# A change to a kernel

A Trainium2 kernel in raw Bass. Each change is traced through the code before it is run; then its result is given, and at the end why.

## The inputs

From the reference program:

~~~python
D_MODEL = 2048
BATCH = 1
SEQ = 128
DEPTH = 2
DEC_BATCH = 1
DEC_SEQ = 256
PAST_LEN = 128
GRID_W = 64
HEAD_DIM = 128
A_Q_HEADS = 8
A_KV_HEADS = 2
B_HEADS = 8
A_WIDTH = A_Q_HEADS * HEAD_DIM
A_KV_WIDTH = A_KV_HEADS * HEAD_DIM
B_WIDTH = B_HEADS * HEAD_DIM
L0_WIDTH = A_WIDTH + B_WIDTH
L0_IN = A_WIDTH + 2 * A_KV_WIDTH + 3 * B_WIDTH + L0_WIDTH
NA_WIN_H = 8
NA_WIN_W = 16
MLA_HEADS = 16
Q_LORA = 512
KV_LORA = 512
QK_NOPE = 128
QK_ROPE = 64
V_DIM = 128
L1_WIDTH = MLA_HEADS * V_DIM
L1_IN = Q_LORA + KV_LORA + QK_ROPE + L1_WIDTH
Q_BLOCK = 128
ROPE_THETA = 10000.0
EPS = 1e-6
NEG_INF = -1e30
kernel_name = 'hybrid_diffusion_prefix_step'
_drawn_inputs = setup_inputs
def setup_inputs(seed: int = 0) -> dict:
    key = jax.random.key(seed)
    ks = jax.random.split(key, 28)
    f32 = jnp.float32
    def nrm(k, shape, scale=1.0):
        return jax.random.normal(k, shape, f32) * scale
    def gain(k, n):
        return 1.0 + 0.05 * jax.random.normal(k, (n,), f32)
    D = D_MODEL
    return {
        'x_prompt': nrm(ks[0], (BATCH, SEQ, D)),
        'x_sample': nrm(ks[1], (DEC_BATCH, DEC_SEQ, D)),
        'cache_l0_a_k': nrm(ks[2], (DEC_BATCH, PAST_LEN, A_KV_HEADS, HEAD_DIM)),
        'cache_l0_a_v': nrm(ks[3], (DEC_BATCH, PAST_LEN, A_KV_HEADS, HEAD_DIM)),
        'cache_l0_b_k': nrm(ks[4], (DEC_BATCH, PAST_LEN, B_HEADS, HEAD_DIM)),
        'cache_l0_b_v': nrm(ks[5], (DEC_BATCH, PAST_LEN, B_HEADS, HEAD_DIM)),
        'cache_l1_ckv': nrm(ks[6], (DEC_BATCH, PAST_LEN, KV_LORA)),
        'cache_l1_krope': nrm(ks[7], (DEC_BATCH, PAST_LEN, QK_ROPE)),
        'c': nrm(ks[8], (DEC_BATCH, D)),
        'c_ctx': nrm(ks[9], (D,)),
        'l0_norm': gain(ks[10], D),
        'l0_ada_w': nrm(ks[11], (D, 3 * D), 0.5 * D ** -0.5),
        'l0_ada_b': nrm(ks[12], (3 * D,), 0.02),
        'l0_w_in': nrm(ks[13], (D, L0_IN), D ** -0.5),
        'l0_q_norm': gain(ks[14], HEAD_DIM),
        'l0_k_norm': gain(ks[15], HEAD_DIM),
        'l0_rpb': nrm(ks[16], (B_HEADS, 2 * NA_WIN_H - 1, 2 * NA_WIN_W - 1), 0.2),
        'l0_w_out': nrm(ks[17], (L0_WIDTH, D), L0_WIDTH ** -0.5),
        'l1_norm': gain(ks[18], D),
        'l1_ada_w': nrm(ks[19], (D, 3 * D), 0.5 * D ** -0.5),
        'l1_ada_b': nrm(ks[20], (3 * D,), 0.02),
        'l1_w_in': nrm(ks[21], (D, L1_IN), D ** -0.5),
        'l1_q_a_norm': gain(ks[22], Q_LORA),
        'l1_w_q_b': nrm(ks[23], (Q_LORA, MLA_HEADS * (QK_NOPE + QK_ROPE)), Q_LORA ** -0.5),
        'l1_kv_a_norm': gain(ks[24], KV_LORA),
        'l1_w_kv_b': nrm(ks[25], (KV_LORA, MLA_HEADS * (QK_NOPE + V_DIM)), KV_LORA ** -0.5),
        'l1_w_out': nrm(ks[26], (L1_WIDTH, D), L1_WIDTH ** -0.5),
        'final_norm': gain(ks[27], D),
    }
def setup_inputs(seed=0):
    import zlib
    import numpy as np
    out = dict(_drawn_inputs(seed))
    spreads = {}
    factors = {'cache_l0_a_k': 8.0,
     'cache_l0_a_v': 8.0,
     'cache_l0_b_k': 38.88,
     'cache_l0_b_v': 32.144,
     'cache_l1_ckv': 5.829,
     'cache_l1_krope': 8.0,
     'l0_q_norm': 8.0,
     'l0_rpb': 64.0,
     'l1_q_a_norm': 8.0,
     'l1_w_q_b': 2.676}
    for name, (base, spread) in spreads.items():
        noise = np.random.default_rng([zlib.crc32(name.encode()), seed]).standard_normal(out[name].shape)
        drawn = base * np.exp(spread * noise) if base else spread * noise
        out[name] = __import__('jax').numpy.asarray(drawn.astype(out[name].dtype))
    for name, factor in factors.items():
        out[name] = (out[name] * factor).astype(out[name].dtype)
    return out
~~~

## The kernel

This version passes the check below. Parts that the changes do not touch are left out, as marked.

~~~python
from contextlib import ExitStack
import numpy as np
import concourse.bass as bass
from concourse import mybir
F32 = mybir.dt.float32
F32R = mybir.dt.float32r
ALU = mybir.AluOpType
ACT = mybir.ActivationFunctionType
X = mybir.AxisListType.X
P = 128
D = 2048
KT = D // P
CH = 512
NT = 3
TOK = NT * P
# ... lines 16 to 22 left out
OWN = P + BESIDE
NEAR = P + OWN
SLOT = 1024
SPC = KT * CH // SLOT
KPS = SLOT // CH
# ... lines 28 to 34 stand in the diff
HALVES = 2 * KT
EPS = 1e-6
SC0 = HEAD ** -0.5
SC1 = (HEAD + ROPE) ** -0.5
GROUP = 4
# ... lines 40 to 43 left out
N_A, N_B, N_OUT, N_GATE, N_H = 2, 2, D // CH, D // CH, 4
# ... lines 45 to 52 left out
W_QL = W_O0 + N_OUT * SPC
W_KR = W_QL + 2 * SPC
W_G = W_KR + 1
W_R = W_G + N_GATE * SPC
# ... lines 57 to 65 left out
M_QL = M_O0 + N_OUT * NT
M_KR = M_QL + 2 * NT
M_G = M_KR + 1
M_R = M_G + N_GATE * NT
# ... lines 70 to 72 left out
T_A_PER = 1 + GROUP + UNITS
T_B_PER = 2 * GROUP + UNITS
T_H_PER = UNITS
T_M = 1
T_A = T_M + SLICES
# ... lines 78 to 83 stand in the diff
X_X1 = X_MOD1 + 2
X_KROW = X_X1 + NT * QUADS
X_QN = X_KROW + 1
X_CKV = X_QN + 4
X_KR = X_CKV + 4
# ... lines 89 to 95 left out
RES_0, ROWS_0 = 1, 1
# ... lines 97 to 100 left out
MM_H = MM_G + 2 * (N_GATE + 2)
# ... lines 102 to 116 left out
        self.before = Pair(index - 1) if index > 0 else None
# ... lines 118 to 121 left out
        self.eng, self.sem, self.k = eng, sem, 0
# ... lines 123 to 129 left out
def build(nc, t_in, t_out):
    ctx = ExitStack()
    with ctx:
# ... lines 133 to 139 left out
        def sem(name):
            return ctx.enter_context(nc.semaphore(name))
# ... lines 142 to 146 left out
        act_f = sb("act_f", [P, KT, TOK], F32, at=lo_at)
# ... lines 148 to 173 left out
        v4 = sb("v4", [P, 4, CH])
        prob = sb("prob", [P, 3, 3 * P])
        probT = sb("probT", [P, 2, 3 * P])
        rows = sb("rows", [P, 6, CH])
        bias_at = top[0]
        bias_room = sb("bias_room", [P, 4, CH])
        bias = sb("bias", [P, GROUP, 2, OWN], at=bias_at)
# ... lines 181 to 199 left out
        mod = sb("mod", [P, 2, 2, KT])
# ... lines 201 to 205 left out
        late_acc = sb("late_acc", [P, 2, CH], F32, at=late_at)
        bias_acc = sb("bias_acc", [P, 2, 2, CH], F32, at=bias_at)
        halves = ada.rearrange("p r (g n) -> p r g n", g=2)
        early_of = [[rows[:, 0:2, :], u[:, 0:2, D - CH:D]], [halves[:, 0], halves[:, 1]],
                    [halves[:, 2], halves[:, 3]], [halves[:, 2], halves[:, 3]]]
# ... lines 211 to 218 stand in the diff
        nmax = sb("nmax", [P, 4]); rsum = sb("rsum", [P, 4]); rinv = sb("rinv", [P, 4])
        assert top[0] <= nc.sbuf_usable_end, top[0] - nc.sbuf_usable_end
        stage = [st[:, 0], st[:, 1]]
        stage_flat = st[:, :, :, :].rearrange("p a t n -> p (a t n)")
# ... lines 223 to 226 left out
        S = [bank("scores0"), bank("scores1")]
        TB = bank("turned")
        OB = bank("attended")
        BX = [S[0], S[1], TB, OB]
        PAIR_BANKS = G + [AD]
        QB = [S[0], S[1], OB]
        raw_in = [sem(f"raw_in{i}") for i in range(RAW_RING)]
        ada_in = [sem(f"ada_in{i}") for i in range(ADA_PAIRS)]
        hi_ready = sem("hi_ready")
        batch_hi = sem("batch_hi"); batch_low = sem("batch_low")
        lo_ready = sem("lo_ready")
# ... lines 238 to 244 stand in the diff
        rows_free = sem("rows_free")
        slice_copied = sem("slice_copied")
        rows_zero = sem("rows_zero")
        x0_done = sem("x0_done"); x0_free = [sem("x0_free_even"), sem("x0_free_odd")]
# ... lines 249 to 251 left out
        x_done = sem("x_done"); x_free = sem("x_free")
# ... lines 253 to 279 left out
        sums_in_b = [{j: KT + n for n, j in enumerate(j for j in range(2, 23) if j % 4 != 1)},
                     {j: 2 * KT + 4 + n
                      for n, j in enumerate((2, 3, 4, 5, 6, 7, 8, 9, 11, 13, 15, 16, 18, 19, 20, 22))}]
        sums_in_units = {n: 2 * KT + (n - 2) // 2 for n in range(2, 10)}
        sums_in_out = {SPC * i + j: 3 * KT + 4 + 6 * (i - 1) + n
                       for i, places in ((1, (0, 1, 2, 4, 5, 6)), (2, (0, 1, 2, 4, 5)))
                       for n, j in enumerate(places)}
        sums_in_out = {at: v + 1 for at, v in sums_in_out.items()}
        sums_in_out[UNITS // NT] = 3 * KT + 4
        V_MOVED = [None, None, 3 * KT - 2, 3 * KT + 4]
        sums_at = [W_A + i * 2 * SPC + j for i in range(N_A) for j in (5, 6, 8, 9, 11, 12, 13, 15)]
        sums_at += [W_B + j for j in sums_in_b[0]] + [W_B + 3 * SPC + j for j in (2, 3, 5, 6)]
        sums_at += [W_B + 4 * SPC + j for j in sums_in_b[1]]
# ... lines 293 to 300 stand in the diff
                return w_hi_ql[:, w - W_QL, :]
            return w_hi[:, w % HI_RING, :]
        def hi_free(w):
            if W_QL <= w < W_QL + LAST:
                return 0
            return w + 1 - HI_RING - (LAST if W_QL + LAST <= w < W_QL + 2 * LAST else 0)
# ... lines 307 to 310 left out
        def pair_bank(index, c):
            return PAIR_BANKS[((N_GATE + 2) * NT + PAIR_PRODUCTS * index + c) % 4]
        def rope_rows(index):
            return (act_h if index < 4 else act_f)[:, EARLY + index % 4, :]
        def bank_of(x):
# ... lines 316 to 318 left out
            return BX[x % 4]
# ... lines 320 to 327 left out
        def _(sp):
            def load_w(w):
                need(sp, w_used, w + 1 - RAW_RING)
                r = w % RAW_RING
                sp.dma_start(w_raw[:, r, :], t_in["w_all"][w])\
                    .then_inc(raw_in[r], 16)
            def load_ada(q):
                need(sp, ada_used, 2 * (q + 1 - ADA_PAIRS))
                sp.dma_start(ada_pair[q % ADA_PAIRS], t_in["ada_first"][q]).then_inc(ada_in[q % ADA_PAIRS], 16)
            sp.dma_start(vec[:], t_in["vectors"]).then_inc(vec_in, 16)
            sp.dma_start(u[:, 0, :], t_in["x_prompt"][0]).then_inc(x_in[0], 16)
            for t in range(2):
                sp.dma_start(u[:, 1 + t, :], t_in["x_sample"][0, t * P:(t + 1) * P, :])\
# ... lines 341 to 349 left out
            load_w(W_A - 1)
            def load_visit(q):
                for i in range(VISIT):
                    p = VISIT * q + i
# ... lines 354 to 364 stand in the diff
                at = (third - 2) * HALVES + 2 * (v % KT) + half
                sp.dma_start(v_ring[:, v % V_RING, :], t_in["ada_all"][at]).then_inc(v_in[v % V_RING], 16)
            def load_gate_sum(v):
                need(sp, gv_used, v + 1 - V_RING)
                at = 3 * HALVES + 2 * (KT - V_GATE + v % V_GATE) + v // V_GATE
                sp.dma_start(gate_ring[:, v % V_RING, :], t_in["ada_all"][at]).then_inc(gv_in[v % V_RING], 16)
            for w in range(W_A, W_A + 2):
                load_w(w)
            sp.wait_ge(ada_used, 2 * HALVES)
# ... lines 374 to 377 left out
            for w in range(W_A + 2, W_END):
                load_w(w)
                slot = w - RAW_RING
                if slot in in_order[:-1]:
                    load_visit(visits[in_order[in_order.index(slot) + 1]])
                for v in range(V_RING, V_END):
                    if sums_at[v - V_RING] == slot:
# ... lines 385 to 394 stand in the diff
                for v in range(V_RING, 2 * V_GATE):
                    if gate_sums_at[v - V_RING] == slot:
                        load_gate_sum(v)
            for t in range(NT):
                out = t_out["y_prompt"][0] if t == 0 else t_out["y_sample"][0, (t - 1) * P:t * P, :]
                if t < NT - 1:
                    sp.wait_ge(y_left, t + 1)
                    sp.dma_start(out[:, 0:Y_CUT], u[:, t, 0:Y_CUT]).then_inc(y_out, 16)
                sp.wait_ge(y_right, 2 * t + 2)
                sp.dma_start(out[:, Y_CUT:D], u[:, t, Y_CUT:D]).then_inc(y_out, 16)
            sp.wait_ge(y_out, 96)
        @block.tensor
        def _(pe):
            def product(out, pairs):
                last = None
                for n, ((ahi, alo), (bhi, blo)) in enumerate(pairs):
# ... lines 411 to 419 left out
            def chunk_slot(w, j, m, made=None, banks=G, depth=NT, tiles=range(NT)):
# ... lines 421 to 424 left out
                for t in tiles:
# ... lines 426 to 428 left out
                    rows_t = slice(t * P, (t + 1) * P)
                    for kk in range(KPS):
                        k = KPS * j + kk
                        first, end = (k == 0), (k == KT - 1)
                        ahi, alo = act_hi[:, k, rows_t], act_lo[:, k, rows_t]
                        pe.matmul(bank_[:], alo, whi[:, kk], start=first, stop=False)
# ... lines 435 to 440 left out
            def slot_tile(w, j, t):
                need(pe, lo_ready, w + 1)
                rows_t = slice(t * P, (t + 1) * P)
                whi, wlo = split_views(w, KPS)
                for kk in range(KPS):
                    k = KPS * j + kk
                    ahi, alo = act_hi[:, k, rows_t], act_lo[:, k, rows_t]
# ... lines 448 to 460 left out
                        last.then_inc(mm_done, 1)
            def turn_batch(b):
                t, q = BATCHES[b]
                pe.wait_ge(xn_ready, (NT if q < QUADS - 1 else 2 * NT) + t + 1)
# ... lines 465 to 471 stand in the diff
                        if j != 1:
                            pe.wait_ge(batch_low, 2 * t + (1 if j == 0 else 2))
                        last = slot_tile(W_QL + j, j, t)
                        if t == NT - 1:
# ... lines 476 to 481 left out
                for j in range(LAST, SPC):
                    if j in (4, 6):
                        pe.wait_ge(batch_low, 9 if j == 4 else 12)
                    chunk_slot(W_QL + j, j, M_QL)
# ... lines 486 to 490 left out
            def ada_visit(slot):
                if slot not in visits:
                    return
                q = visits[slot]
                if q == 0:
                    need(pe, rows_free, ROWS_0)
                    need(pe, slice_copied, SLICES)
                for i in range(VISIT):
# ... lines 499 to 501 left out
                    for gg in range(2):
                        g = 2 * half + gg
                        last = pe.matmul(AD[32 * g:32 * g + 32, :], silu_c[:, k, :],
                                         p_ring[:, p % P_RING, gg * CH:(gg + 1) * CH], start=(k == 0),
# ... lines 506 to 512 stand in the diff
                    last = pe.matmul(AD[32 * g:32 * g + 32, :], silu_c[:, k, :], spare[2 * k + g // 2][:, g % 2],
                                     start=(k == 0), stop=(k == SHARED - 1), tile_position=(0, 32 * g))
                if k == SHARED - 1:
                    last.then_inc(spare_used, 1)
# ... lines 517 to 523 left out
            def third_sums(n):
                pe.wait_ge(column_set, 1)
                pe.wait_ge(v_used, 2 * KT * (n + 1))
                need(pe, rows_free, ROWS_0 + 1 + n)
# ... lines 528 to 531 left out
            def gate_sums():
                pe.wait_ge(gv_used, 2 * V_GATE)
                pe.wait_ge(x_free, X_QN)
# ... lines 535 to 538 left out
            def ada_slice(e, visits):
                for v in visits:
                    if v == 0:
                        need(pe, slice_copied, e)
                    for half in range(2):
                        at = SPC * e + 2 * v + half
                        landed(pe, ada_in, at // 2)
                        slot = ada_pair[at // 2 % ADA_PAIRS][:, at % 2 * SLOT:(at % 2 + 1) * SLOT]
# ... lines 547 to 553 left out
            def gather_slice(e):
                need(pe, slice_copied, e + 1)
                need(pe, t_free, T_M + e)
                turn(TB, [rows[:, e % 2, b * P:(b + 1) * P] for b in range(4)]).then_inc(t_done, 1)
# ... lines 558 to 567 left out
            def turn_out(x, parts, width=P, height=P):
                need(pe, x_free, x + 1 - len(BX))
                turn(bank_of(x), parts, width, height).then_inc(x_done, 1)
# ... lines 571 to 688 left out
            for i in range(N_B):
                w0, m = W_B + i * 4 * SPC, (M_B + i * 4 * NT)
                tau, n0 = (T_B + i * T_B_PER), (N_UB + i * UNITS)
                for j in range(3 * SPC):
                    if j == 3 * SPC - 1:
                        need(pe, t_free, tau + 2 * GROUP)
                        if i == N_B - 1:
                            pe.wait_ge(x_free, X_U0 + EARLY)
# ... lines 697 to 736 left out
            for i in range(N_OUT - 1):
                for j in range(SPC if i < N_OUT - 2 else SPC - LAST):
# ... lines 739 to 741 left out
                    if i == N_OUT - 2 and j == 2:
                        pe.wait_ge(rows_free, ROWS_0 + 3)
                        for which in range(2):
                            turn_out((X_MOD1 + which), [rows[:, 3 + which, b * P:(b + 1) * P] for b in range(4)])
            last_slots(W_QL, {SPC - 3: [0], SPC - 2: [1]})
            first_latent_chunk()
            for j in range(SPC):
                chunk_slot((W_QL + SPC + j), j, (M_QL + NT))
            w = W_KR
            pe.wait_ge(rows_free, ROWS_0 + 4)
# ... lines 752 to 760 left out
            last.then_inc(w_used, 1)
            for i in range(N_GATE - 1):
                for j in range(SPC):
                    chunk_slot(W_G + i * SPC + j, j, M_G + i * NT, banks=gate_banks(i), depth=4)
# ... lines 765 to 771 stand in the diff
            pe.wait_ge(kvn_ready, 2)
            pe.wait_ge(lc_in, 32)
            for j in range(SPC):
                chunk_slot(W_G + (N_GATE - 1) * SPC + j, j, M_G + (N_GATE - 1) * NT,
                           banks=gate_banks(N_GATE - 1), depth=4)
                if j < 4:
                    turn_out((X_QN + j), token_blocks(stage[0], j * P))
                else:
                    k = j - 4
                    turn_out((X_CKV + k), [v4[:, kt, k * P:(k + 1) * P] for kt in range(4)])
                if j == SPC - 1:
                    turn_out(X_KR, [krows[:, kt, :, :].rearrange("p s d -> p (s d)") for kt in range(4)])
            def rope_chunk(c):
                m, banks = M_R + c * NT, gate_banks(N_GATE + c)
                if c == 0:
                    pe.wait_ge(x_free, X_CKV)
                for j in range(R_SLOTS):
# ... lines 789 to 791 left out
                    for t in range(NT):
                        if j == 0:
                            pe.wait_ge(evac, m + t + 1 - 4)
                        rows_t = slice(t * P, (t + 1) * P)
                        for kk in range(KPS):
                            k = KPS * j + kk
                            pe.matmul(banks[t][:], qn_lo[:, k, rows_t], whi[:, kk], start=(k == 0), stop=False)
                            pe.matmul(banks[t][:], qn_hi[:, k, rows_t], wlo[:, kk], start=False, stop=False)
                            last = pe.matmul(banks[t][:], qn_hi[:, k, rows_t], whi[:, kk], start=False,
# ... lines 801 to 804 left out
            def turn_rope(index):
# ... lines 806 to 808 left out
                if index == 0:
                    pe.wait_ge(x_free, X_R)
                turn_out(X_R + index, token_blocks(stage[c], index % 4 * P))
            def pair_product(g, c):
# ... lines 813 to 816 left out
                if c == 2 and g.before is None:
                    pe.wait_ge(x_free, X_KR)
                pe.wait_ge(evac, g.m + c + 1 - 4)
                bank_ = pair_bank(g.index, c)
                if c == 4 and g.index >= 2:
                    pe.wait_ge(x_free, X_U1 + 2 * (g.index - 2) + 1)
                if c == 0 and g.index >= 3:
                    pe.wait_ge(x_free, X_U1 + 2 * (g.index - 3) + 2)
# ... lines 825 to 831 left out
                else:
                    for n in range(2):
                        kt = 2 * (c - 4) + n
                        rows_t = slice(kt * P, (kt + 1) * P)
# ... lines 836 to 839 left out
            def score_pair(g, t):
# ... lines 841 to 844 left out
                rows_t = slice(t * P, (t + 1) * P)
# ... lines 846 to 862 left out
            def pair_attention(g, following):
                for t in range(NT):
# ... lines 865 to 877 left out
                    if following is None:
                        if t == 0:
                            pe.wait_ge(x_free, X_U1 + EARLY)
# ... lines 881 to 902 left out
            pe.wait_ge(x_free, X_U1)
# ... lines 904 to 915 left out
        def _(act):
            copy = lambda out, in_, scale=1.0: act.activation(out, in_, ACT.Copy, scale=scale)
# ... lines 918 to 925 left out
                    .then_inc(hi_ready, 1)
            def act_high(k):
                act.wait_ge(h_ready, k + 1)
                copy(act_hi[:, k, :], act_f[:, k, :]).then_inc(hhi, 1)
# ... lines 930 to 941 stand in the diff
            def turned_high(x, out, width):
                need(act, x_done, x + 1)
                copy(out, bank_of(x)[:, 0:width]).then_inc(xhi, 1)
            def tile_done(m, w, t):
# ... lines 946 to 949 left out
            def evacuate(m, w, outs, scale=1.0, banks=G):
                for t, out in enumerate(outs):
                    tile_done(m, w, t)
                    copy(out, banks[t][:], scale).then_inc(evac, 1)
            def evacuate_gate(m, w, col, tiles=range(NT), banks=G):
                for t in tiles:
                    tile_done(m, w, t)
                    copy(u[:, t, col:col + CH], banks[t][:], 0.5)
                    act.activation(stage[1][:, t, :], banks[t][:], ACT.Tanh, scale=0.5).then_inc(evac, 1)
            def exponent(n, t, full=3 * P):
# ... lines 960 to 963 left out
                act.activation(prob[:, n % 3, 0:width], S[n % 2][:, 0:width], ACT.Exp,
                               bias=nmax[:, n % 4:n % 4 + 1],
                               accum_out=rsum[:, n % 4:n % 4 + 1]).then_inc(p_ready, 1)
            def copy_turned(tau, out, cols, scale=1.0):
                need(act, t_done, tau + 1)
                copy(out, TB[:, 0:cols], scale).then_inc(t_free, 1)
# ... lines 970 to 973 left out
            def square_sums(rows_, sizes, at, width, before):
                for t, tile in enumerate(sizes):
# ... lines 976 to 979 left out
            act.dma_start(ident[:], t_in["ident"]).then_inc(ident_in, 16)
            act.wait_ge(vec_in, 16)
            act.activation(half_tanh[:], vecT[:, 0:2, :], ACT.Tanh, scale=0.5).then_inc(tanh_ready, 1)
# ... lines 983 to 987 left out
            def copy_slice(e):
                act.wait_ge(ada_used, SPC * (e + 1))
                need(act, t_done, T_M + e - 1)
                copy(rows[:, e % 2, :], AD[:]).then_inc(slice_copied, 1)
            def token_copies(tiles):
                for k in tiles:
                    act.wait_ge(x0_done, k + 1)
                    copy(act_f[:, k, :], QB[k % len(QB)][:, 0:TOK]).then_inc(x0_free[1], 1)
# ... lines 996 to 1021 left out
            for i in range(N_A):
                m, tau, n0 = (M_A + i * (2 * NT)), (T_A + i * T_A_PER), (N_UA + i * UNITS)
                for j in range(SPC):
# ... lines 1025 to 1032 left out
                    if j == 1:
# ... lines 1034 to 1037 left out
                        copy(k_group, v4[:, :, slice(i * HEAD, i * HEAD + HEAD)]).then_inc(group_copied, 1)
# ... lines 1039 to 1065 left out
            for i in range(N_B):
# ... lines 1067 to 1092 left out
                if i == N_B - 1:
                    act.wait_ge(rows_free, ROWS_0 + 2)
# ... lines 1095 to 1169 left out
            for t in range(NT):
                act.wait_ge(evac, M_QL + 1 + t)
# ... lines 1172 to 1176 left out
            for t in range(NT):
                act.wait_ge(evac, M_QL + NT + 1 + t)
# ... lines 1179 to 1181 left out
            for i in range(N_GATE):
                for j in range(SPC if i < N_GATE - 1 else SPC - 1):
                    if i == N_GATE - 1:
                        if j == 0:
                            act.wait_ge(rows_free, ROWS_0 + 5)
# ... lines 1187 to 1199 left out
            act.wait_ge(gate_done, (N_A + N_B + N_GATE) * NT)
# ... lines 1201 to 1207 left out
            def rope_copy(index):
                act.wait_ge(x_done, X_R + index + 1)
                copy(rope_rows(index), bank_of(X_R + index)[:, 0:TOK]).then_inc(x_free, 1)
# ... lines 1211 to 1272 left out
        def _(dve):
# ... lines 1274 to 1283 left out
            def modulate(k):
                for v, cols in ((0, slice(0, P)), (1, slice(P, TOK))):
                    last = dve.tensor_scalar(act_f[:, k, cols], act_f[:, k, cols], mod[:, 1, v, k:k + 1],
                                             mod[:, 0, v, k:k + 1], ALU.mult, ALU.add)
                last.then_inc(h_ready, 1)
            def act_low(k):
# ... lines 1290 to 1295 stand in the diff
                dve.wait_ge(batch_hi, b + 1)
                dve.tensor_tensor(act_lo[at], act_f[at], act_hi[at].bitcast(F32), ALU.subtract)\
                    .then_inc(batch_low, 1)
            def token_copies(tiles):
                for k in tiles:
                    dve.wait_ge(x0_done, k + 1)
                    dve.tensor_copy(act_f[:, k, :], QB[k % len(QB)][:, 0:TOK]).then_inc(x0_free[0], 1)
            def modulation(first, third, gain):
                for which in range(2):
                    x = first + which
                    dve.wait_ge(x_done, x + 1)
                    for v in range(2):
                        part = BX[x % 4][:].rearrange("p (j g q) -> p q g j", j=4, g=4)[:, v]
                        out = mod[:, which, v, :].rearrange("p (g j) -> p g j", g=4)
                        if which == 0:
                            ins = dve.tensor_copy(out, part)
                        else:
                            ins = dve.scalar_tensor_tensor(
                                out=out, in0=part, scalar=1.0,
                                in1=vecT[:, gain, :].rearrange("p (g j) -> p g j", g=4),
                                op0=ALU.add, op1=ALU.mult)
                        if v == 0:
                            own.add(ins)
                    ins.then_inc(x_free, 1)
                dve.wait_ge(x_free, first + 2)
                own.sync()
            def modulation_slice(e):
                need(dve, t_done, T_M + e + 1)
                at = slice(KPS * e, KPS * (e + 1))
                out = mod[:, :, :, at]
# ... lines 1326 to 1331 left out
                own.add(dve.tensor_tensor(mod[:, 1, :, at], mod[:, 1, :, at],
                                          spread(vecT[:, 2, at], [[0, 2], [1, KPS]]), ALU.mult))
                own.sync()
            def add_rows(third_at, used, count):
# ... lines 1336 to 1338 left out
                dve.tensor_tensor(rows_at, AD[:], rows_at, ALU.add).then_inc(rows_free, 1)
            def add_sums(third_at, part, bank_, count):
                dve.wait_ge(summed, count)
                rows_at = rows[part, third_at, :]
                dve.tensor_tensor(rows_at, bank_[part, :], rows_at, ALU.add).then_inc(rows_free, 1)
# ... lines 1344 to 1351 left out
            def part_product(at, v):
                part, k = at // KT, at % KT
                slot = v_ring[:, at % V_RING, :].rearrange("p (g n) -> p g n", g=2)
# ... lines 1355 to 1385 left out
            def token_sum(t, squares):
# ... lines 1387 to 1390 left out
                dve.tensor_scalar(ms[:, t:t + 1], total, 1.0 / D, EPS, ALU.mult, ALU.add).then_inc(ms_ready, 1)
            def last_residual(t, m, w_end):
                if t < NT - 1:
                    dve.wait_ge(mm_done, finished(m) + t + 1)
                else:
                    dve.wait_ge(w_used, w_end)
                dve.tensor_tensor(stage[0][:, t, :], G[t][:], gate_bc[:, min(t, 1), D - CH:D], ALU.mult)\
                    .then_inc(evac, 1)
                dve.wait_ge(evac, m + t + 1)
                dve.tensor_tensor(u[:, t, D - CH:D], stage[0][:, t, :], stage[1][:, t, :],
                                  ALU.add).then_inc(res_done, 1)
# ... lines 1402 to 1446 left out
            def output(n, t, col):
# ... lines 1448 to 1452 left out
                dve.scalar_tensor_tensor(out=at, in0=OB[:, n % 4 * P:(n % 4 + 1) * P],
                                         scalar=rinv[:, n % 4:n % 4 + 1], in1=at,
                                         op0=ALU.mult, op1=ALU.mult).then_inc(o_done, 1)
            def finish_gate(m, gates, col, tiles=range(NT)):
                for t in tiles:
                    need(dve, evac, m + t + 1)
                    at = u[:, t, col:col + CH]
                    dve.scalar_tensor_tensor(out=at, in0=stage[1][:, t, :], scalar=1.0, in1=at,
                                             op0=ALU.add, op1=ALU.mult).then_inc(gate_done, 1)
                need(dve, gate_done, gates + tiles[-1] + 1)
            def turned_low(x, hi, out, width, high_at):
                dve.wait_ge(xhi, high_at + 1)
                dve.tensor_tensor(out, bank_of(x)[:, 0:width], hi.bitcast(F32), ALU.subtract)\
                    .then_inc(x_free, 1)
# ... lines 1467 to 1503 left out
            for first, counts in ((N_UA, (s_done, mx_ready, p_ready, pv_done, o_done)),
                                  (T_M, (t_done, t_free)), (RES_0, (res_done,)),
                                  (ROWS_0, (rows_free,))):
                for count in counts:
                    dve.memset(begun[:, columns:columns + 1], 0.0).then_inc(count, first)
# ... lines 1509 to 1515 left out
            dve.tensor_scalar(silu_c[:, :, 0:2].rearrange("p k v -> p v k"), half_tanh[:], 0.5, None,
                              ALU.mult).then_inc(silu_ready, 1)
# ... lines 1518 to 1550 left out
            for i in range(N_A):
                m, tau, n0 = (M_A + i * (2 * NT)), (T_A + i * T_A_PER), (N_UA + i * UNITS)
                for j in range(SPC):
# ... lines 1554 to 1558 left out
                    if j == 1:
# ... lines 1560 to 1568 left out
                        dve.tensor_tensor(x[0], x[0], r[0], ALU.mult).then_inc(qn_ready, 1)
                    if j == 2:
                        turn_halves(x[1], GROUP, HEAD, cos0[:, 0, :])
                        dve.tensor_tensor(x[1], x[1], r[1], ALU.mult).then_inc(qn_ready, 1)
                    if j == 3:
# ... lines 1574 to 1576 left out
                        dve.tensor_tensor(x[2], x[2], r[2], ALU.mult).then_inc(qn_ready, 1)
# ... lines 1578 to 1649 left out
            for j in range(SPC - 2):
                split_lo(W_QL - SPC + j + 2)
# ... lines 1652 to 1658 left out
            def normalise_token(t, cols, stored):
                dve.wait_ge(rstd_ready, POW_X1 + t + 1)
                dve.wait_ge(*stored)
                dve.tensor_scalar(u[:, t, cols], u[:, t, cols], rstd[:, t:t + 1], None, ALU.mult)\
                    .then_inc(xn_ready, 1)
            first, rest = slice(0, D - CH), slice(D - CH, D)
            split_lo(W_QL)
            last_residual(0, M_QL - NT, W_QL)
            split_lo(W_QL + 1)
            trunk_sum(0)
# ... lines 1669 to 1694 stand in the diff
                    gate_products(W_QL + c * SPC + j)
                    if c == 0 and j == 4:
                        add_rows(5, spare_used, 1)
            split_lo(W_G + 1)
            dve.wait_ge(ss_ready, SS_LAT)
            dve.wait_ge(gain_in, 32)
            mean_squares(2 * NT, 1.0 / CH)
            split_lo(W_G + 2)
            dve.wait_ge(rstd_ready, POW_LAT + 1)
            for t in range(NT):
                x = stage[0][:, t, :]
                dve.scalar_tensor_tensor(out=x, in0=x, scalar=rstd[:, t:t + 1], in1=gain_ql[:],
                                         op0=ALU.mult, op1=ALU.mult).then_inc(qn_ready, 1)
            split_lo(W_G + 3)
            for t in range(NT):
                x = v4[:, KEY_TILE[t], :]
                own.add(dve.scalar_tensor_tensor(out=x, in0=x, scalar=rstd[:, NT + t:NT + t + 1],
                                                 in1=gain_kv[:], op0=ALU.mult, op1=ALU.mult))
            split_lo(W_G + 4)
            dve.wait_ge(x_done, X_KROW + 1)
            dve.wait_ge(late_in, 3 * 16)
            place = BX[X_KROW % 4]
            sides = place[:, 0:TOK].rearrange("p (t s d) -> p t s d", t=NT, s=2)
# ... lines 1718 to 1721 left out
            dve.tensor_tensor(krows[:, 2:4, 0, :], krows[:, 2:4, 0, :], sides[:, 1:3, 1, :], ALU.add)\
                .then_inc(x_free, 1)
            dve.wait_ge(x_free, X_KROW + 1)
# ... lines 1725 to 1727 left out
            dve.wait_ge(lc_in, 32)
            own.add(dve.tensor_copy(krows[:, :, 1, :], krows[:, :, 0, :]))
            own.sync()
            dve.memset(ms[:, 15:16], 1.0).then_inc(kvn_ready, 1)
            for i in range(N_GATE - 1):
# ... lines 1733 to 1739 stand in the diff
            for j in range(SPC):
                if j < 4:
                    turned_low(X_QN + j, qn_hi[:, j, :], qn_lo[:, j, :], TOK, XH_QN + j)
                else:
                    turned_low(X_CKV + j - 4, ckv_hi[:, j - 4, :], ckv_lo[:, j - 4, :], KEYS, XH_CKV + j - 4)
                split_lo(W_G + done * SPC + j + 2)
            dve.wait_ge(x_done, X_KR + 1)
            dve.tensor_copy(krT[:], BX[X_KR % 4][:]).then_inc(x_free, 1)
# ... lines 1748 to 1797 left out
            def earlier_sums():
                first = SS_LAT + (N_OUT - 1) * NT
                dve.wait_ge(ss_ready, first)
# ... lines 1801 to 1811 left out
            def scale_middle(t):
                dve.wait_ge(rstd_ready, POW_Y + t + 1)
                part = u[:, t, Y_CUT:D - CH]
                dve.tensor_scalar(part, part, rstd[:, t:t + 1], None, ALU.mult).then_inc(y_right, 1)
            def scale_last(t):
                part = u[:, t, D - CH:D]
                dve.scalar_tensor_tensor(out=part, in0=part, scalar=rstd[:, t:t + 1], in1=fnorm[:, D - CH:D],
                                         op0=ALU.mult, op1=ALU.mult).then_inc(y_right, 1)
# ... lines 1820 to 1849 left out
        def _(pool):
# ... lines 1851 to 1862 left out
            pool.memset(rows[:, 2:6, :], 0.0).then_inc(rows_zero, 1)
# ... lines 1864 to 1869 left out
            for sliced, name, tile in ((3, "cos0", cos0), (4, "sin0", sin0)):
                pool.wait_ge(h_ready, sliced * KPS)
                pool.dma_start(tile[:], t_in[name]).then_inc(const_in, 16)
            for a, (sliced, name) in enumerate(((5, "cache_l0_a_k"), (6, "cache_l0_a_v"))):
                pool.wait_ge(h_ready, sliced * KPS)
                pool.dma_start(cached[:, a], t_in[name][0].rearrange("t h d -> t (h d)")).then_inc(cache_in, 16)
# ... lines 1876 to 1890 left out
            for name, tile in (("mask", mask), ("cos1", cos1), ("sin1", sin1)):
                pool.dma_start(tile[:], t_in[name]).then_inc(late_in, 16)
# ... lines 1893 to 1899 left out
            for i in range(N_B):
# ... lines 1901 to 1904 left out
                pool.dma_start(kcache[:], kc[:, slice(i * CH, i * CH + CH)]).then_inc(kc_in, 16)
                pool.dma_start(v4[:, 1, :], vc[:, slice(i * CH, i * CH + CH)]).then_inc(vc_in, 16)
# ... lines 1907 to 1913 left out
                pool.dma_start(kb[:, slice(i * CH, i * CH + CH)], stage[1][:, 0, :]).then_inc(kb_out, 16)
                need(pool, evac, m + 2 * NT)
                pool.dma_start(vb[:, slice(i * CH, i * CH + CH)], v4[:, 0, :]).then_inc(vb_out, 16)
            def gate_rows(layer, third, after):
                pool.wait_ge(rows_free, ROWS_0 + 1 + 4 * layer)
                for v in range(2):
                    pool.dma_start(gate_dram[layer, v].rearrange("(g n) -> g n", g=4),
                                   rows[v:v + 97:32, third, :]).then_inc(grow_out, 16)
# ... lines 1922 to 1926 left out
            for i in range(N_OUT):
                need(pool, res_done, (RES_0 + i * NT))
                cols = slice(i * CH, i * CH + CH)
                pool.dma_start(stage[1][:, 0, :], t_in["x_prompt"][0][:, cols]).then_inc(res_in, 16)
# ... lines 1931 to 1943 left out
            pool.dma_start(v4[:, 1, :], t_in["cache_l1_ckv"][0]).then_inc(lc_in, 16)
            pool.dma_start(krows[:, 1, 0, :], t_in["cache_l1_krope"][0]).then_inc(lc_in, 16)
            power(POW_LAT, 2 * NT)
            pool.wait_ge(kvn_ready, 2)
            pool.dma_start(t_out["ckv"][0], v4[:, 0, :]).then_inc(side_out, 16)
# ... lines 1949 to 1951 left out
            for i in range(N_OUT):
                need(pool, res_done, (RES_0 + (N_OUT + i) * NT))
                pool.dma_start(stage[1], x1_dram[:, :, slice(i * CH, i * CH + CH)]).then_inc(res_in, 16)
# ... lines 1955 to 1964 left out
SS_LAT = SS_OUT0 + N_OUT * NT + 2 * NT
# ... lines 1966 to 1975 left out
def lay_out(x):
# ... lines 1977 to 2001 left out
    first = arrays["w_all"][:2 * SPC].reshape(2, SPC, P, SLOT)
    arrays["w_all"][:2 * SPC] = first.transpose(1, 0, 2, 3).reshape(2 * SPC, P, SLOT)
    rows = np.stack([f["l0_ada_w"], f["l1_ada_w"]]).reshape(2, KT, P, 3, 2, SLOT)\
        .transpose(0, 3, 1, 4, 2, 5).reshape(6 * HALVES, P, SLOT)
    arrays["ada_all"] = np.ascontiguousarray(rows[2 * HALVES:])
    first = f["l0_ada_w"][:, :2 * D].reshape(SPC // 2, 2, KPS, P, 2, SLICES, KPS * P)
# ... lines 2008 to 2044 left out
def kernel(**inputs):
# ... lines 2046 to 2049 left out
    t_in = {n: nc.dram_tensor(f"in_{n}", a.shape, F32, kind="ExternalInput").ap()
# ... lines 2051 to 2057 left out
~~~

## The check

Each version is built for the chip and then run in the instruction-level simulator with its race detector on. The run must end, and the outputs must be finite and agree with the reference within bounds. A version can fail by a data race, a semaphore race, a deadlock, NaN or inf, wrong values, a read of memory that it has not written, or a refusal by the build. The simulator fills memory that was never written with NaN and refuses most reads of bytes that still belong to an earlier tile.

## Change 1, to the kernel above

~~~diff
--- before.py
+++ after.py
@@ -28,7 +28,7 @@
 RAW_RING, HI_RING, ADA_RING = 6, 3, 7
 ADA_PAIRS = 5
 V_RING, P_RING = 3, 4
-SHARED = 4
+SHARED = 2
 V_GATE = KT - SHARED
 SUMS = [(4, 0), (4, 1), (3, 0), (3, 1)]
 SLICES = KT // KPS
@@ -78,6 +78,7 @@
 T_B = T_A + N_A * T_A_PER
 T_H = T_B + N_B * T_B_PER
 QUADS, QUAD = 4, KT // 4
+HELPED = (0, 2, 4, 7, 10)
 BATCHES = [(t, q) for t in range(NT) for q in (0, 1)] + [(t, q) for q in (2, 3) for t in range(NT)]
 X_U0 = 0
 X_MOD1 = X_U0 + KT
@@ -211,8 +212,7 @@
         sums_of = early_of[:2] + [[rows[:, 0:2, :], late_acc[:]], [bias_acc[:, 0], bias_acc[:, 1]]]
         spare_k = sb("spare_k", [P, 2, 2, CH], F32, at=kT_at)
         spare_q = sb("spare_q", [P, 2, CH], F32, at=qT_at)
-        spare = [spare_k[:, 0], spare_k[:, 1], spare_q[:], v4[:, 2:4, :],
-                 bias_acc[:, 0], bias_acc[:, 1], rows[:, 0:2, :], late_acc[:]]
+        spare = [spare_k[:, 0], spare_k[:, 1], spare_q[:], v4[:, 2:4, :]]
         ada_flat = ada.rearrange("p r n -> p (r n)")
         ada_pair = [ada_flat[:, 2 * q * SLOT:2 * (q + 1) * SLOT] for q in range(3)]
         ada_pair += [sb("ada_bias_room", [P, 2 * SLOT], at=bias_at)[:], sb("ada_key_room", [P, 2 * SLOT], at=kT_at)[:]]
@@ -238,7 +238,7 @@
         w_used = sem("w_used")
         ada_used = sem("ada_used")
         p_in = [sem(f"p_in{i}") for i in range(P_RING)]; p_used = sem("p_used"); spare_used = sem("spare_used")
-        spare_in = [sem("spare_in0"), sem("spare_in1")]
+        spare_in = sem("spare_in")
         v_in = [sem(f"v_in{i}") for i in range(V_RING)]; v_used = sem("v_used")
         gv_in = [sem(f"gv_in{i}") for i in range(V_RING)]; gv_used = sem("gv_used")
         column_set = sem("column_set"); summed = sem("summed")
@@ -293,8 +293,8 @@
         sums_at += [W_O0 + j for j in sorted(sums_in_out)]
         V_END = len(SUMS) * KT
         assert len(sums_at) == V_END
-        gate_sums_at = [W_QL + j for j in range(6, 2 * SPC)] + [W_G + j for j in range(4, SPC)] \
-            + [W_G + SPC + j for j in (0, 1, 2, 4, 5, 6)] + [W_G + 2 * SPC + j for j in range(4)]
+        gate_sums_at = [W_QL + j for j in range(6, 2 * SPC)] + [W_G + j for j in range(3, SPC)] \
+            + [W_G + SPC + j for j in range(SPC - 1)] + [W_G + 2 * SPC + j for j in range(6)]
         assert len(gate_sums_at) == 2 * V_GATE
         def hi_slot(w):
             if W_QL <= w < W_QL + LAST:
@@ -354,11 +354,10 @@
                     need(sp, p_used, p + 1 - P_RING)
                     sp.dma_start(p_ring[:, p % P_RING, :], t_in["ada_all"][p])\
                         .then_inc(p_in[p % P_RING], 16)
-            def load_spare(first):
-                for n in range(4):
-                    place = spare[4 * first + n]
-                    sp.dma_start(place, t_in["ada_all"][3 * HALVES + 4 * first + n]
-                                 .rearrange("p (g n) -> p g n", g=2)).then_inc(spare_in[first], 16)
+            def load_spare():
+                for n, place in enumerate(spare):
+                    sp.dma_start(place, t_in["ada_all"][3 * HALVES + n]
+                                 .rearrange("p (g n) -> p g n", g=2)).then_inc(spare_in, 16)
             def load_sum(v):
                 need(sp, v_used, v + 1 - V_RING)
                 third, half = SUMS[v // KT]
@@ -385,10 +384,7 @@
                         load_sum(v)
                 if slot == W_O0 + 2 * SPC:
                     sp.wait_ge(o_done, N_UH)
-                    load_spare(0)
-                if slot == W_QL - SPC + 2:
-                    sp.wait_ge(rows_free, ROWS_0 + 3)
-                    load_spare(1)
+                    load_spare()
                 if slot == W_QL + LAST:
                     for v in range(V_RING):
                         load_gate_sum(v)
@@ -465,7 +461,7 @@
                 turn_out(X_X1 + b, [u[:, t, k * P:(k + 1) * P] for k in range(QUAD * q, QUAD * (q + 1))])
             def first_latent_chunk():
                 for t in range(NT):
-                    for k in ((0,), (1, 2), (3,))[t]:
+                    for k in ((), (0,), (1,))[t]:
                         spare_row(k)
                     need(pe, evac, M_QL + t + 1 - NT)
                     for j in range(LAST):
@@ -506,7 +502,7 @@
                                          stop=(k == KT - 1), tile_position=(0, 32 * g))
                     last.then_inc(p_used, 1)
             def spare_row(k):
-                pe.wait_ge(spare_in[k // 2], 64)
+                pe.wait_ge(spare_in, 2 * SHARED * 16)
                 if k == 0:
                     pe.wait_ge(rows_free, ROWS_0 + 3)
                 for g in range(4):
@@ -765,7 +761,7 @@
                     if i == 0 and j == 0:
                         pe.wait_ge(evac, M_KR + 1)
                         turn_out(X_KROW, [krot[:, t * P:(t + 1) * P] for t in range(NT)])
-                    if i == N_GATE - 2 and j == 5:
+                    if i == N_GATE - 2 and j == 6:
                         gate_sums()
             pe.wait_ge(rows_free, ROWS_0 + 5)
             pe.wait_ge(qn_ready, N_A * NT + NT)
@@ -930,12 +926,14 @@
             def batch_high(b):
                 t, q = BATCHES[b]
                 rows_t, v = slice(t * P, (t + 1) * P), min(t, 1)
-                act.wait_ge(x_done, X_X1 + b + 1)
-                for n in range(QUAD):
-                    k = QUAD * q + n
-                    last = act.activation(act_f[:, k, rows_t], BX[(X_X1 + b) % 4][:, n * P:(n + 1) * P],
-                                          ACT.Identity, bias=mod[:, 0, v, k:k + 1], scale=mod[:, 1, v, k:k + 1])
-                last.then_inc(x_free, 1)
+                if b not in HELPED:
+                    act.wait_ge(x_done, X_X1 + b + 1)
+                    for n in range(QUAD):
+                        k = QUAD * q + n
+                        last = act.activation(act_f[:, k, rows_t], BX[(X_X1 + b) % 4][:, n * P:(n + 1) * P],
+                                              ACT.Identity, bias=mod[:, 0, v, k:k + 1],
+                                              scale=mod[:, 1, v, k:k + 1])
+                    last.then_inc(x_free, 1)
                 act.wait_ge(x_free, X_X1 + b + 1)
                 quad = slice(QUAD * q, QUAD * (q + 1))
                 copy(act_hi[:, quad, rows_t], act_f[:, quad, rows_t]).then_inc(batch_hi, 1)
@@ -1290,6 +1288,16 @@
                 dve.wait_ge(hhi, k + 1)
                 dve.tensor_tensor(act_lo[:, k, :], act_f[:, k, :], act_hi[:, k, :].bitcast(F32),
                                   ALU.subtract).then_inc(hlo, 1)
+            def batch_modulate(b):
+                t, q = BATCHES[b]
+                rows_t, v = slice(t * P, (t + 1) * P), min(t, 1)
+                dve.wait_ge(x_done, X_X1 + b + 1)
+                dve.wait_ge(x_free, X_X1 + b)
+                for n in range(QUAD):
+                    k = QUAD * q + n
+                    last = dve.tensor_scalar(act_f[:, k, rows_t], BX[(X_X1 + b) % 4][:, n * P:(n + 1) * P],
+                                             mod[:, 1, v, k:k + 1], mod[:, 0, v, k:k + 1], ALU.mult, ALU.add)
+                last.then_inc(x_free, 1)
             def batch_lower(b):
                 t, q = BATCHES[b]
                 at = (slice(None), slice(QUAD * q, QUAD * (q + 1)), slice(t * P, (t + 1) * P))
@@ -1669,26 +1677,33 @@
             split_lo(W_QL + 2)
             normalise_token(0, first, (x1_out, 16 * (N_OUT - 1)))
             last_residual(1, M_QL - NT, W_QL)
+            batch_modulate(0)
             trunk_sum(1)
             batch_lower(0)
             normalise_token(1, first, (x1_out, 16 * (N_OUT - 1)))
+            last_residual(2, M_QL - NT, W_QL)
             batch_lower(1)
-            last_residual(2, M_QL - NT, W_QL)
+            batch_modulate(2)
             trunk_sum(2)
             batch_lower(2)
             batch_lower(3)
             normalise_token(2, first, (x1_out, 16 * (N_OUT - 1)))
+            batch_modulate(4)
             split_lo(W_QL + 3)
             batch_lower(4)
             batch_lower(5)
             for t in range(NT):
                 normalise_token(t, rest, (x1_last[t], 16))
             split_lo(W_QL + 4)
-            for b in range(6, 9):
-                batch_lower(b)
+            batch_modulate(7)
+            batch_lower(6)
+            batch_lower(7)
+            batch_lower(8)
             split_lo(W_QL + 5)
-            for b in range(9, 12):
-                batch_lower(b)
+            batch_modulate(10)
+            batch_lower(9)
+            batch_lower(10)
+            batch_lower(11)
             for c in range(2):
                 for j in range(4 if c == 0 else 0, SPC):
                     split_lo(W_QL + c * SPC + j + 2)
@@ -1733,7 +1748,7 @@
                 for j in range(3 if i == 0 else 0, SPC):
                     split_lo(W_G + j + 2 + i * SPC)
                     gate_products(W_G + j + i * SPC)
-                    if i == N_GATE - 2 and j == 6:
+                    if i == N_GATE - 2 and j == 7:
                         add_sums(5, slice(None), S[0], 3)
                 finish_gate((M_G + i * NT), ((N_A + N_B) * NT + i * NT), i * CH)
             done = N_GATE - 1
~~~

### Trace

1. Hunks in order.
- `SHARED` 4→2, so `V_GATE` 12→14.
- `HELPED = (0, 2, 4, 7, 10)` is new.
- `spare` shrinks to four places: `spare_k` halves, `spare_q`, `v4[:, 2:4]`.
- `spare_in` becomes one semaphore.
- `gate_sums_at` is respread.
- `load_spare` runs once; the second load and its `rows_free` wait go.
- `first_latent_chunk` issues spare rows at tiles 1 and 2.
- `spare_row` waits for 64.
- PE `gate_sums` moves from j 5 to 6.
- ACT `batch_high` skips the affine for helped batches.
- DVE gains `batch_modulate`: reads BX banks and `mod`, writes `act_f`, increments `x_free`.
- DVE order around the batches changes; `last_residual(2)` moves up.
- `add_sums(5, ...)` moves from j 6 to 7.

2. Counts. SLOT 1024 and CH 512 give SPC = 8, KPS = 2. New `gate_sums_at`: range(6,16) is 10, range(3,8) is 5, range(7) is 7, range(6) is 6; total 28 = 2·14, so the assertion holds. DVE visits W_QL+4..W_QL+15 in its c loop, then W_G+3.. because j starts at 3 for i = 0. Every listed slot, W_G+3 included, gets a `gate_products` call.

3. Rows of `ada_all`. Spare rows are `3 * HALVES + n`, n = 0..3, i.e. k = 0,1 with two halves; `spare[2 * k + g // 2]` indexes 0..3. Gate products start at `2 * (KT - V_GATE + v % V_GATE)`: v = 0 gives row 2, v = 13 row 15, v = 14 row 2 of the second half. All sixteen k are covered once. The body of `gate_products` is left out; its ring and count are otherwise symbolic.

4. Spare semaphore. Four DMAs add 16 each; the wait is `2 * SHARED * 16` = 64, the full total, so a partial count cannot satisfy it. The Trainium skill on DMA says only the full increment means the data landed; 64 is that.

5. Could the removed `sp.wait_ge(rows_free, ROWS_0 + 3)` have protected a later SP load? PE waits for the same value at i = N_OUT-2, j = 2, slot W_O0+26. Any SP load at slot W_QL+LAST follows `load_w`, which needs `w_used` past W_QL+LAST, so past that PE wait. The order survives. The places formerly loaded second (`bias_acc`, `rows`, `late_acc`) only lose a user.

6. Do spare places live long enough? Row 1 now runs at tile 2 rather than tile 1. `v4[:, 2:4]` is next filled by evacuation of the second latent chunk, whose PE products follow; TensorE matmuls complete in program order, so that evacuation is after row 1. `AD`: start at k = 0 in each of four separate quadrants, stop at k = 1, `spare_used` once at k == SHARED-1. `add_rows(5, spare_used, 1)` still finds tile 2 as the place of the increment.

7. `batch_modulate` operands: in0 PSUM fp32, scalars `[P,1]` fp32 in SBUF, output SBUF fp32. One PSUM tensor input, legal on VectorE. mult by `mod[:,1]`, add `mod[:,0]` equals ACT's scale and bias.

8. `x_free` order, since two engines now increment it. b = 0: DVE waits `x_free >= X_X1`, which its own modulation reached. ACT does no affine for 0 but waits X_X1+1 before its copy, so ACT's increment for b = 1 follows DVE's. b = 2: DVE waits X_X1+2, after ACT's. b = 7 waits for ACT's 6; ACT's 8 follows its wait for 7. b = 10 waits for 9; 11 follows 10. X_KROW's increment follows `batch_lower(11)`, hence `batch_hi` 12. The increments form one chain.

9. `act_f` hazards. DVE waits `x_done` X_X1+b+1, the wait that ACT had, so old PE reads of that region are ordered as for ACT. `act_hi` copies after `x_free`; `batch_lower` waits `batch_hi`. The four writes share the last one's increment; ScalarE/VectorE queues are strict FIFO, and the copy waits on that last completion. PE reuses the bank only past `x_free`. No bank is shared at that moment: ACT's neighbouring batch sits in another of the four.

10. `mod` before b = 0: the `modulation` call is left out, but no printed line after `normalise_token(0, ...)` contains it, and the batch turn needs that token's `xn_ready`; it therefore precedes in DVE order.

11. Deadlock at the early batches. What is LAST? `hi_free` for W_QL+LAST subtracts HI_RING+LAST; the earlier occupant of the same residue mod 3 is w-6, so LAST = 3. PE's tile-wise slots need low parts W_QL..W_QL+2, all split before `batch_modulate(0)`. So delaying `split_lo(W_QL + 3)` behind `batch_modulate(4)` cannot hold up the tile-wise slots.

12. b = 0: PE's turn needs `xn_ready` NT+1, given by `normalise_token(0)` earlier. It stands before `trunk_sum(1)`, so whichever order ACT has for its squares and batch 0, DVE has supplied both. `last_residual(2)` waits `w_used` W_QL; PE needs only turns 0 and 1 before that, whose `x_free` limits are X_X1-3 and X_X1-2. b = 2: token 1 normalised, lowers 0 and 1 done, so tile 0 can run. b = 4: token 2 normalised, lowers 0..3 done, `evac` of all three residuals given; tiles 0 and 1 can run. Nothing later on DVE is needed.

13. b = 7: lowers 0..5 done, low slots to W_QL+4 split; `x_free` X_X1+7 needs ACT's batch 6 only. b = 10: `batch_low` 9 reached, W_QL+5 split, all `rest` normalised, so PE can pass j = 4 and 5. The exact PE places of the turns are left out; no place consistent with the `batch_low` waits closes a cycle.

14. Gate tail, i = 2. Last product is at W_G+21 (j = 5), after `split_lo(W_G+23)`. PE runs slot W_G+22, then `gate_sums` waits `gv_used` 28. Load 27 is issued at slot `gate_sums_at[24]` = W_G+18, with `load_w(W_G+24)` needing `w_used` W_G+19: no circle. DVE j = 7 splits W_G+25, whose high part needs `w_used` W_G+23, reached by slot W_G+22 before `gate_sums`.

15. Question: ACT waits `rows_free, ROWS_0 + 5` at i = 3, j = 0; could it hold the high part of W_G+25, now needed before `add_sums`? ACT's split lines are left out. DVE's last gate loop reaches W_G+33; ACT's loop ends at i = 3, j = 6. A lead of 2 puts W_G+25 at i = 2, j = 7, before the wait. A lead of 1 would hang, and would fit poorly with DVE's own lead of 2.

16. S[0]: `gate_sums` waits `x_free` X_QN; X_QN = 31 uses bank 3, and the next S[0] turn, x = 32, is after `rows_free` ROWS_0+5. Clean.

17. Weighing: no fault found. Riskiest new access is DVE's read of BX and write of `act_f`, closed by `dve.wait_ge(x_done, X_X1 + b + 1)` and `dve.wait_ge(x_free, X_X1 + b)`. Residual risk is a hang through unseen ACT order. The forecast is a pass.

Verdict before the run: it passes the check (chance of passing: 82 in 100).

### Result

The version passed the check. It also gave the right result on a Trainium2 chip.

## Why change 1 passed

A near version failed with a data race:

~~~text
PsumBankConflict: PSUM bank conflict (core 0): Activation READ(turned) and the earlier DVE READ(turned) both use PSUM bank 6, partitions 0-31, and nothing orders them: the earlier instruction is DVE instruction #642 and engine Activation is only synchronized with DVE instructions through #640.
[cut]
~~~

From that version to this one (the hunks that bear on the fault; 3 others are left out):

~~~diff
--- before.py
+++ after.py
@@ -79,5 +79,5 @@
 T_H = T_B + N_B * T_B_PER
 QUADS, QUAD = 4, KT // 4
-HELPED = 2
+HELPED = (0, 2, 4, 7, 10)
 BATCHES = [(t, q) for t in range(NT) for q in (0, 1)] + [(t, q) for q in (2, 3) for t in range(NT)]
 X_U0 = 0
@@ -234,5 +234,5 @@
         ada_in = [sem(f"ada_in{i}") for i in range(ADA_PAIRS)]
         hi_ready = sem("hi_ready")
-        batch_hi = sem("batch_hi"); batch_mod = sem("batch_mod"); batch_low = sem("batch_low")
+        batch_hi = sem("batch_hi"); batch_low = sem("batch_low")
         lo_ready = sem("lo_ready")
         w_used = sem("w_used")
@@ -927,12 +927,12 @@
                 t, q = BATCHES[b]
                 rows_t, v = slice(t * P, (t + 1) * P), min(t, 1)
-                act.wait_ge(x_done, X_X1 + b + 1)
-                for n in range(QUAD - HELPED):
-                    k = QUAD * q + n
-                    if n == QUAD - HELPED - 1:
-                        act.wait_ge(batch_mod, b + 1)
-                    last = act.activation(act_f[:, k, rows_t], BX[(X_X1 + b) % 4][:, n * P:(n + 1) * P],
-                                          ACT.Identity, bias=mod[:, 0, v, k:k + 1], scale=mod[:, 1, v, k:k + 1])
-                last.then_inc(x_free, 1)
+                if b not in HELPED:
+                    act.wait_ge(x_done, X_X1 + b + 1)
+                    for n in range(QUAD):
+                        k = QUAD * q + n
+                        last = act.activation(act_f[:, k, rows_t], BX[(X_X1 + b) % 4][:, n * P:(n + 1) * P],
+                                              ACT.Identity, bias=mod[:, 0, v, k:k + 1],
+                                              scale=mod[:, 1, v, k:k + 1])
+                    last.then_inc(x_free, 1)
                 act.wait_ge(x_free, X_X1 + b + 1)
                 quad = slice(QUAD * q, QUAD * (q + 1))
@@ -1293,9 +1293,10 @@
                 rows_t, v = slice(t * P, (t + 1) * P), min(t, 1)
                 dve.wait_ge(x_done, X_X1 + b + 1)
-                for n in range(QUAD - HELPED, QUAD):
+                dve.wait_ge(x_free, X_X1 + b)
+                for n in range(QUAD):
                     k = QUAD * q + n
                     last = dve.tensor_scalar(act_f[:, k, rows_t], BX[(X_X1 + b) % 4][:, n * P:(n + 1) * P],
                                              mod[:, 1, v, k:k + 1], mod[:, 0, v, k:k + 1], ALU.mult, ALU.add)
-                last.then_inc(batch_mod, 1)
+                last.then_inc(x_free, 1)
             def batch_lower(b):
                 t, q = BATCHES[b]
~~~

In every batch of four k tiles, all four reads come from one PSUM bank, `BX[(X_X1 + b) % 4]`. Sharing this work between ScalarE and VectorE could put both on that bank at once.

The near version did so. DVE read n = 2 and 3, while ACT read n = 0 and 1. `act.wait_ge(batch_mod, b + 1)` stood only before the last ACT read, n = 1, so n = 0 ran with nothing ordering it against DVE's reads. The message reports two reads of "turned", an ACT one and an earlier DVE one. X_X1 is 18 and 18 % 4 = 2, which is `TB`; the pair is likely b = 0, 4 or 8, but the message does not name the batch.

The passing version gives whole batches away. `if b not in HELPED:` keeps ACT off a helped batch's bank. `dve.wait_ge(x_free, X_X1 + b)` puts DVE after every earlier batch has been released, and ACT's `act.wait_ge(x_free, X_X1 + b + 1)` puts its next batch after DVE's. So the increments of `x_free` by two engines form one chain.

The rule comes from the message and from the Trainium skill's PSUM page: two engines on one bank and quadrant collide, reads against reads included, and the chip does not arbitrate. The near version on a chip: not run.

The trace in hindsight. Steps 8 and 9 decided it: step 8 chains the `x_free` increments, and step 9 says "No bank is shared at that moment". The near version broke exactly that.

Recounted: 10 + 5 + 7 + 6 = 28; X_KROW = 30, X_QN = 31; load 27 falls on index 24, W_G+18.

Resting on left-out lines or inference: step 3 (body of `gate_products`), step 6 (when `v4` is refilled), step 10 (the place of the `modulation` call), step 11 (LAST = 3), step 13 (where PE turns the batches) and step 15 (ACT's lead in splitting weights). The pass settles the hang doubts of steps 11 to 15 for this build, though not the values guessed there.

To carry over. When PSUM reads are divided between ScalarE and VectorE, check by bank and quadrant that every read of one engine, not only its last, is ordered with the other's, even if both only read. When both engines then increment one semaphore and waits name each single count, as those on `x_free` do here, check that each increment that follows one of the other engine waits for it.
